# A change to a kernel

A Trainium2 kernel in raw Bass. Each change is traced through the code before it is run; then its result is given, and at the end why.

## The inputs

From the reference program:

~~~python
D_MODEL = 1024
BATCH = 1
SEQ = 128
DEPTH = 2
DEC_BATCH = 1
DEC_SEQ = 512
PAST_LEN = 128
GRID_W = 64
HEAD_DIM = 64
MLA_HEADS = 6
MLA_Q_LORA = 256
MLA_KV_LORA = 128
MLA_NOPE = 64
MLA_ROPE = 32
MLA_V = 64
NA_HEADS = 4
NA_WIN_ROWS = 8
NA_WIN_COLS = 16
GQA_HEADS = 6
GQA_KV_HEADS = 2
MIX_W = MLA_HEADS * MLA_V + NA_HEADS * HEAD_DIM + GQA_HEADS * HEAD_DIM
D_FF = -(-8 * D_MODEL // (3 * 256)) * 256
ROPE_THETA = 10000.0
Q_BLOCK = 128
EPS = 1e-6
NEG_INF = -1e30
OFF_CKV = MLA_Q_LORA
OFF_KROPE = OFF_CKV + MLA_KV_LORA
OFF_NA = OFF_KROPE + MLA_ROPE
OFF_GQA = OFF_NA + 3 * NA_HEADS * HEAD_DIM
OFF_GK = OFF_GQA + GQA_HEADS * HEAD_DIM
OFF_GV = OFF_GK + GQA_KV_HEADS * HEAD_DIM
IN_COLS = OFF_GV + GQA_KV_HEADS * HEAD_DIM
kernel_name = 'hybrid_mla_natten_gqa_diffusion_step'
~~~

The reference program's inputs, by name, type and shape:

~~~text
x_prompt: float32 [1, 128, 1024]
x_sample: float32 [1, 512, 1024]
cache_mla_ckv: float32 [1, 2, 128, 128]
cache_mla_krope: float32 [1, 2, 128, 32]
cache_na_k: float32 [1, 2, 128, 4, 64]
cache_na_v: float32 [1, 2, 128, 4, 64]
cache_gqa_k: float32 [1, 2, 128, 2, 64]
cache_gqa_v: float32 [1, 2, 128, 2, 64]
c: float32 [1, 1024]
c_ctx: float32 [1024]
w_ada: float32 [2, 1024, 6144]
b_ada: float32 [2, 6144]
norm_mix_g: float32 [2, 1024]
norm_ffn_g: float32 [2, 1024]
w_in: float32 [2, 1024, 1824]
mla_q_norm_g: float32 [2, 256]
mla_kv_norm_g: float32 [2, 128]
w_q_up: float32 [2, 256, 576]
w_kv_up: float32 [2, 128, 768]
na_rpb: float32 [2, 4, 15, 31]
gqa_q_norm_g: float32 [2, 64]
gqa_k_norm_g: float32 [2, 64]
w_out: float32 [2, 1024, 1024]
w_gate: float32 [2, 1024, 2816]
w_up: float32 [2, 1024, 2816]
w_down: float32 [2, 2816, 1024]
final_norm_g: float32 [1024]
~~~

## The kernel

This version passes the check below. Parts that the changes do not touch are left out, as marked.

~~~python
from contextlib import ExitStack
import concourse.bass as bass
from concourse import mybir
F32 = mybir.dt.float32
F32R = mybir.dt.float32r
ALU = mybir.AluOpType
ACT = mybir.ActivationFunctionType
AX = mybir.AxisListType
P = 128
DM = 1024
KD = DM // P
LAT, CTX, T = 512, 128, 640
HALF = T // 2
NT = T // P
DEPTH = 2
EPS = 1e-6
GRID_W, ROWS = 64, 8
OFF_CKV, OFF_KR, OFF_NA = 256, 384, 416
NA_Q, NA_K, NA_V = OFF_NA, OFF_NA + 256, OFF_NA + 512
OFF_G = OFF_NA + 768
G_K = OFF_G + 384
G_V = OFF_G + 512
IN_COLS = G_V + 128
IC = 8
ICW = IN_COLS // IC
QW = 576
FB = 2816 // 256
NADA = 48
ADA1 = 16
RING1, RING2, RING3 = 9, 4, 7
FIRST = list(range(ADA1))
REST = list(range(ADA1, NADA))
REST_AT = [0, 0, 5, 10, 15, 20, 24, 28, 32]
AHEAD = [list(range(NADA * b // FB, NADA * (b + 1) // FB)) for b in range(FB)]
KEYS = 768
WIN = 713
MLA_SCALE = 96.0 ** -0.5
HD_SCALE = 0.125
HEADS = [("na", h) for h in range(4)] + [("mla", h) for h in range(6)] + [("gqa", h) for h in range(6)]
PAIR_TILE = [3, 4, 0, 1, 2, 5, 6, 7]
NH = len(HEADS)
NP = NH // 2
UNITS = 5 * NH
TS = 5 * NH + NP
NA_M = [(0, 1), (0, 2), (1, 3), (2, 3)]
NA_OFF = [0, 256, 640, 1024]
NA_COLS = 1280
def na_range(m):
    if m == 4:
        return 0, 3
    ns = [n for n in range(4) if NA_M[n][0] <= m <= NA_M[n][1]]
    return ns[0], ns[-1]
def normaliser(g):
    na = HEADS[g][0] == "na"
    return {"pool": (0, 4) if na else (0, 1, 4), "act": (1, 2) if na else (2,), "dve": (3,)}
def normalised(engine, g):
    return sum(len(normaliser(h)[engine]) for h in range(g))
def key_slot(g):
    kind, h = HEADS[g]
    return (h // 3, h % 3 == 0) if kind == "gqa" else (g % 2, True)
def prep_steps(g):
    kind, h = HEADS[g]
    if kind == "mla":
        s = [("Qa", g), ("Qb", g), ("Ka", g), ("Kb", g)]
        if h < 2:
            s.append(("Kpe", g))
        return s
    return [("Ka", g), ("Qa", g), ("Qb", g)] if key_slot(g)[1] else [("Qa", g), ("Qb", g)]
def schedule():
    def prep(g):
        steps = [("BM", g)] if g < NH and HEADS[g][0] == "na" else []
        if g < NH:
            steps += [("C", g)] + [("M",) + s for s in prep_steps(g)]
        if g >= 1 and g % 2 == 1:
            steps += [("M", "Va", g - 1), ("M", "Vb", g - 1)] if HEADS[g - 1][0] == "mla" else [("V", g - 1)]
        return steps
    slots = 5 * NH + 7
    extra = [[] for _ in range(2 * slots)]
    def spread(steps, first, count, leave=()):
        places = [i for i in range(2 * count) if i not in leave]
        for n, st in enumerate(steps):
            extra[2 * first + places[n * len(places) // len(steps)]].append(st)
    for g in range(NH):
        spread(prep(g + 1), 5 * g, 5, (2, 3) if g % 2 else (9,))
    spread([("KR", t) for t in range(4)] + [("QR", t) for t in range(4)], 0, 15)
    spread([("GS", t) for t in range(NT)] + [("GR",)], 8, 16)
    spread([("WK",)], 6, 1)
    spread([("GZ", t) for t in range(NT)], 25, 18)
    order = [("BM", 0)]
    trans = []
    for g in range(NH):
        trans += [("T", g, m) for m in range(5)]
    for n in range(slots):
        if n < 5 * NH:
            order.append(("S", n // 5, n % 5))
        k = n - 6
        prompt = k >= 10 and k % 10 == 0
        if prompt:
            order += [("TP", k // 10 - 1), ("OL", k // 10 - 1)]
        order += extra[2 * n]
        if 0 <= k < len(trans):
            order.append(trans[k])
        if prompt:
            order.append(("OP", k // 10 - 1))
        for i in (1, 2):
            g = (n - i - 3) // 5
            if n >= i + 3 and (n - i - 3) % 5 == 0 and g < NH and i in normaliser(g)["act"]:
                order.append(("N", g, i))
        order += extra[2 * n + 1]
    return order
SCHED = schedule()
HEAD0 = [("M",) + s for s in prep_steps(0)]
MISC = [s[1:] for s in HEAD0 + SCHED if s[0] == "M"]
MISC_AT = {s: n for n, s in enumerate(MISC)}
NM = len(MISC)
T_AT = {s: n for n, s in enumerate([s for s in SCHED if s[0] in ("T", "TP")])}
S_AT = {s: n for n, s in enumerate([s for s in SCHED if s[0] == "S"])}
NV = 5
def kind_of_pair(pair):
    return HEADS[2 * pair][0]
def v_at(pair):
    return pair if pair < 2 else pair - 3
def last_t_of(g):
    return T_AT[("T", g, 4)]
def build(nc, a, out):
    ctx = ExitStack()
    with ctx:
        def sem(name):
            return ctx.enter_context(nc.semaphore(name))
        def sb(name, shape, dt=F32, scope=ctx):
            return scope.enter_context(nc.sbuf_tensor(name, shape, dt))
        x = sb("x", [P, KD, T])
        s0 = ExitStack()
        pT3 = sb("pT3", [P, 2, 512], F32R, s0)
        s0.close()
        ada_w = sb("ada_w", [P, 2, DM])
        mod = sb("mod", [P, DEPTH, NADA, 2])
        coef = sb("coef", [P, 2, KD, 2])
        rstd = sb("rstd", [P, T])
# ... lines 140 to 144 left out
        g8 = sb("g8", [P, 512])
        rope = sb("rope", [P, 4, 2, 96])
        mask = sb("mask", [P, NA_COLS // ROWS])
        ident = sb("ident", [P, P])
        ones = sb("ones", [P, P])
        stat = sb("stat", [P, NT, 10])
# ... lines 151 to 157 left out
        rsum = sb("rsum", [P, UNITS])
        rinv = sb("rinv", [P, UNITS])
# ... lines 160 to 207 left out
        V = sb("V", [P, 2, 2, 6, 192], F32R)
        K = sb("K", [P, 2, 2, KEYS], F32R)
        Q = sb("Q", [P, 2, 2, T], F32R)
        pT = sb("pT", [P, 2, 2, 512], F32R)
        probs = sb("probs", [P, 2, 4, T])
        probs_p = sb("probs_p", [P, 4, P])
        ztmp = sb("ztmp", [P, 512])
        wkv_raw = sb("wkv_raw", [P, KEYS])
        ps = ctx.enter_context(nc.psum_tensor("ps", [P, 8, 512], F32))
# ... lines 217 to 246 left out
        cstat = sem("cstat")
        cstat_ms = sem("cstat_ms")
        cstat_rms = sem("cstat_rms")
# ... lines 250 to 258 left out
        g_norm = sem("g_norm")
# ... lines 260 to 269 left out
        v_hi = sem("v_hi")
        v_ready = sem("v_ready")
        s_ready = sem("s_ready")
        biased = sem("biased")
        max_ready = sem("max_ready")
        exp_done = sem("exp_done")
        rinv_ready = sem("rinv_ready")
        p_ready = sem("p_ready")
        p2_ready = sem("p2_ready")
        p3_ready = sem("p3_ready")
        pT_ps = sem("pT_ps")
        pT_hi = sem("pT_hi")
        pT_ready = sem("pT_ready")
        pv_done = sem("pv_done")
# ... lines 284 to 299 left out
        mm_ready = sem("mm_ready")
        act_hi = sem("act_hi")
        act_ready = sem("act_ready")
        dve_own = sem("dve_own")
        dots = sem("dots")
        pool_own = sem("pool_own")
        act_own = sem("act_own")
        y_ready = sem("y_ready")
        passed_pe = sem("passed_pe")
        passed_sc = sem("passed_sc")
        passed_po = sem("passed_po")
        y_out = sem("y_out")
        XD = KD + FB * KD
        def settled(eng, passed):
            eng.sem_inc(passed, 1)
        block = ctx.enter_context(nc.Block())
        def v_slots(pair, q, t0, n):
            v = V[:, pair % 2, q, t0:t0 + n, :]
            return bass.AP(tensor=v.tensor, offset=v.offset, ap=[list(v.ap[0]), [192, n], [128, 2], [1, 64]])
        def v_sources(g, q):
            kind, h = HEADS[g]
            pair = g // 2
            res = []
            for slot in range(2):
                c0 = NA_V + 64 * (h + slot) if kind == "na" else G_V + 64 * ((h + slot) // 3)
                cc = 64 * (h + slot) if kind == "na" else 64 * ((h + slot) // 3)
                cache = vc_na if kind == "na" else vc_g
                d0 = 128 * slot
                res.append((V[:, pair % 2, q, 0:NT, d0:d0 + 64], z[:, 0:NT, c0:c0 + 64], V[:, pair % 2, 0, 0:NT, d0:d0 + 64]))
                res.append((V[:, pair % 2, q, 5, d0:d0 + 64], cache[:, cc:cc + 64], V[:, pair % 2, 0, 5, d0:d0 + 64]))
            return res
        def ring_of(l, t):
            if l:
                return RING3, t
            return (RING1, t) if t < ADA1 else (RING2, t - ADA1)
        def ada_slot(l, t):
            ring, n = ring_of(l, t)
            slot = n % ring
            if slot < 2:
                where = ada_w[:, slot]
            elif l:
                where = ada_wf[:, slot - 2]
            elif slot < RING2:
                where = ada_wq[:, slot - 2]
            else:
                where = ada_w1[:, slot - RING2]
            return where, ada_in[slot], 16 * (len(slot_users(l, t)) + 1), l * NADA + t
        def slot_users(l, t):
            slot = ring_of(l, t)[1] % ring_of(l, t)[0]
            tiles = [(m, u) for m in range(l + 1) for u in range(t if m == l else NADA)]
            return [(m, u) for m, u in tiles if ring_of(m, u)[1] % ring_of(m, u)[0] == slot]
        def pT_at(n, q, c0, c1):
            return pT3[:, q, c0:c1] if n % 3 == 2 else pT[:, n % 3, q, c0:c1]
        def in_flight(u, lag):
            return ([u - lag] if u >= lag else []) + (list(range(UNITS - lag, UNITS)) if u == UNITS - 1 else [])
        def reciprocals(ve, l, u):
            for w in in_flight(u, 2):
                ve.wait_ge(exp_done, l * UNITS + w + 1)
                ve.reciprocal(rinv[:, w:w + 1], rsum[:, w:w + 1]).then_inc(rinv_ready, 1)
                norm_unit(ve, "dve", l, w)
        def norm_unit(eng, who, l, u):
            g, i = u // 5, u % 5
            if i not in normaliser(g)[who]:
                return
            kind = HEADS[g][0]
            if i == 4:
                t = probs_p[:, g % 4, :]
            elif kind == "na":
                t = probs[:, g % 2, i, 0:(NA_M[i][1] - NA_M[i][0] + 2) * P]
            else:
                t = probs[:, g % 2, i, :]
            eng.wait_ge(rinv_ready, l * UNITS + u + 1)
            if who == "act":
                settled(eng, passed_sc)
                eng.activation(t, t, ACT.Copy, scale=rinv[:, u:u + 1]).then_inc(p2_ready, 1)
            elif who == "dve":
                eng.tensor_scalar(t, t, rinv[:, u:u + 1], None, ALU.mult).then_inc(p3_ready, 1)
            else:
                settled(eng, passed_po)
                eng.tensor_scalar(t, t, rinv[:, u:u + 1], None, ALU.mult).then_inc(p_ready, 1)
        @block.sync
        def _(sp):
            def ada_load(l, t):
                dst, arrived, _, _ = ada_slot(l, t)
                before = slot_users(l, t)
                if before:
                    m, u = before[-1]
                    sp.wait_ge(dots, 2 * (m * NADA + u + 1))
                sp.dma_start(dst, a["w_adaT"][l, t * P:(t + 1) * P, :]).then_inc(arrived, 16)
            def wi_load(l, c):
                if c >= 2:
                    sp.wait_ge(wi_ready, l * IC + c - 1)
                sp.dma_start(wi_raw[:, c % 2], a["w_in"][l, :, c * ICW:(c + 1) * ICW]
                             .rearrange("(k p) n -> p k n", p=P)).then_inc(wi_in[c % 2], 16)
            for l in range(DEPTH):
                if l == 0:
                    sp.dma_start(silu_c[:], a["cond"].unsqueeze(0).broadcast_to([P, 2, DM])).then_inc(cond_in, 16)
                    for t in FIRST:
                        ada_load(l, t)
# ... lines 399 to 471 left out
        def _(pe):
            def split_mm(dst, lh, ll, rh, rl, start, stop):
                pe.matmul(dst, lh, rh, start=start, stop=False, skip_group_check=True)
                pe.matmul(dst, lh, rl, start=False, stop=False, skip_group_check=True)
                return pe.matmul(dst, ll, rh, start=False, stop=stop, skip_group_check=True)
            def sum_squares(n):
                pe.wait_ge(acc_ready, n * (KD - 1))
                for j in range(2):
                    m = pe.matmul(ps[:, j, 0:HALF], ones[:], rstd[:, j * HALF:(j + 1) * HALF],
                                  start=True, stop=True, skip_group_check=True)
                m.then_inc(ss_done, 1)
            prev7 = [None]
            def take7(l):
                done, per_layer, n = prev7[0]
                pe.wait_ge(done, l * per_layer + n)
# ... lines 487 to 534 left out
            for l in range(DEPTH):
# ... lines 536 to 586 left out
                def flush(keep):
                    while len(pending) > keep:
                        pending.pop(0)()
                for s in SCHED:
# ... lines 591 to 620 left out
                    elif s[0] == "T":
                        _, g, mt = s
                        kind = HEADS[g][0]
                        n = T_AT[s]
                        if mt == 0:
                            pe.wait_ge(p_ready, l * normalised("pool", NH) + normalised("pool", g + 1) - 1)
                            pe.wait_ge(p2_ready, l * normalised("act", NH) + normalised("act", g + 1))
                            pe.wait_ge(p3_ready, l * NH + g + 1)
                        if n >= 2:
                            pe.wait_ge(pT_ready, l * TS + n - 1)
                        a0, a1 = na_range(mt) if kind == "na" else (0, 3)
                        for i in range(a0, a1 + 1):
                            if kind == "na":
                                m0, m1 = NA_M[i]
                                pos = (m1 - m0 + 1 if mt == 4 else mt - m0) * P
                            else:
                                pos = mt * P
                            m = pe.transpose(ps[:, 4 + n % 2, i * P:(i + 1) * P], probs[:, g % 2, i, pos:pos + P], ident[:])
                        m.then_inc(pT_ps, 1)
                        flush(1)
                        def pv(g=g, mt=mt, n=n, a0=a0, a1=a1):
                            pair, slot = g // 2, g % 2
                            if slot == 0 and mt == 0:
                                if kind_of_pair(pair) == "mla":
                                    pe.wait_ge(misc_done, l * NM + MISC_AT[("Vb", 2 * pair)] + 1)
                                else:
                                    pe.wait_ge(v_ready, l * NV + v_at(pair) + 1)
                                if pair > 0:
                                    pe.wait_ge(o_ready, l * 2 * NP + 2 * pair - 1)
                            pe.wait_ge(pT_ready, l * TS + n + 1)
                            vt = 5 if mt == 4 else mt
                            c0, c1 = a0 * P, (a1 + 1) * P
                            lh, ll = (V[:, pair % 2, q, vt, 64 * slot:64 * slot + P] for q in range(2))
                            m = split_mm(ps[:, 6, c0:c1], lh, ll, pT_at(n, 0, c0, c1), pT_at(n, 1, c0, c1),
                                         slot == 0 and mt == 0, False)
                            m.then_inc(pv_done, 1)
                        pending.append(pv)
                    elif s[0] == "TP":
                        pair = s[1]
                        n = T_AT[s]
                        pe.wait_ge(p_ready, l * normalised("pool", NH) + normalised("pool", 2 * pair + 2))
                        pe.wait_ge(pT_ready, l * TS + n - 1)
                        for slot in range(2):
                            m = pe.transpose(ps[:, 4 + n % 2, slot * P:(slot + 1) * P], probs_p[:, (2 * pair + slot) % 4, :], ident[:])
                        m.then_inc(pT_ps, 1)
                        flush(1)
                        def pvp(pair=pair, n=n):
                            pe.wait_ge(pT_ready, l * TS + n + 1)
                            take7(l)
                            for slot in range(2):
                                lh, ll = (V[:, pair % 2, q, 4, 64 * slot:64 * slot + P] for q in range(2))
                                c0, c1 = slot * P, (slot + 1) * P
                                m = split_mm(ps[:, 7, 0:P], lh, ll, pT_at(n, 0, c0, c1), pT_at(n, 1, c0, c1),
                                             slot == 0, slot == 1)
                            m.then_inc(pv_done, 1)
                            prev7[0] = (o_ready, 2 * NP, 2 * pair + 2)
                        pending.append(pvp)
# ... lines 678 to 709 left out
                    def down(o, j, hf_):
                        cols = slice(hf_ * HALF, (hf_ + 1) * HALF)
                        return split_mm(ps[:, 2 * (o % 4) + hf_, 0:HALF], dw[:, 0, j, o * P:(o + 1) * P],
                                        dw[:, 1, j, o * P:(o + 1) * P], act[:, j, 0, cols], act[:, j, 1, cols],
                                        j == 0, j == 1)
# ... lines 715 to 739 left out
        def _(sc):
            def square(n, x_first, k):
                sc.wait_ge(x_done, x_first + k)
                if k >= 2:
                    sc.wait_ge(acc_ready, n * (KD - 1) + max(1, k - 2))
                sc.activation(sq[:, k % 2], x[:, k], ACT.Square).then_inc(sq_ready, 1)
            def rms(n):
                sc.wait_ge(ms_ready, n)
                sc.activation(rstd[:], rstd[:], ACT.Sqrt).then_inc(rms_ready, 1)
            def modulated(l, nrm):
                base = l * 2 * KD + nrm * KD
                sc.wait_ge(coef_done, l * 2 + nrm + 1)
                for k in range(KD):
                    sc.wait_ge(tn_ready, base + k + 1)
                    for q, (c0, c1) in enumerate(((0, LAT), (LAT, T))):
                        i = sc.activation(hT[:, k, 0, c0:c1], tn[:, k % 2, c0:c1], ACT.Identity,
                                          bias=mod[:, l, 24 * nrm + k, q:q + 1], scale=coef[:, nrm, k, q:q + 1])
                    i.then_inc(h_hi, 1)
            def cached_keys(l, g):
                kind, h = HEADS[g]
                gb, (kb, new_keys) = g % 2, key_slot(g)
                if g >= 2:
                    sc.wait_ge(s_ready, l * UNITS + 5 * (g - 1))
                if kind == "na":
                    sc.activation(K[:, kb, 0, LAT:640], kc_na[:, h, :], ACT.Copy).then_inc(kc_hi, 1)
                elif kind == "gqa" and new_keys:
                    sc.activation(K[:, kb, 0, LAT:640], kc_g[:, h // 3, :], ACT.Copy).then_inc(kc_hi, 1)
                elif kind == "mla" and h < 2:
                    sc.activation(K[64:96, kb, 0, LAT:640], kc_pe[64:96, :], ACT.Copy).then_inc(kc_hi, 1)
# ... lines 769 to 822 left out
            for l in range(DEPTH):
# ... lines 824 to 834 left out
                def wi_split(c):
                    sc.wait_ge(wi_in[c % 2], 16 * (l * (IC // 2) + c // 2 + 1))
                    if c >= 2:
                        sc.wait_ge(z_ps, l * IC * NT + (c - 1) * NT)
                    sc.activation(wi[:, c % 2, 0], wi_raw[:, c % 2], ACT.Copy).then_inc(wi_hi, 1)
# ... lines 840 to 880 left out
                for n in range(2 * NT):
                    t, j = n // 2, n % 2
                    sc.wait_ge(qm_ps, l * 2 * NT + n + 1)
                    sc.activation(qm[:, t, j * 288:(j + 1) * 288], ps[:, 4 + n % 3, 0:288], ACT.Copy).then_inc(qm_done, 1)
                sc.wait_ge(qm_ps, l * 2 * NT + 2 * NT)
                sc.wait_ge(wq_ready, l + 1)
                sc.wait_ge(vz_done, l + 1)
                for s in SCHED:
# ... lines 889 to 891 left out
                    elif s[0] in ("T", "TP"):
# ... lines 893 to 895 left out
                        else:
                            a0, a1 = na_range(s[2]) if HEADS[s[1]][0] == "na" else (0, 3)
                            c0, c1 = a0 * P, (a1 + 1) * P
                        sc.wait_ge(pT_ps, l * TS + n + 1)
                        if n >= 3:
                            sc.wait_ge(pv_done, l * TS + n - 2)
                        sc.activation(pT_at(n, 0, c0, c1), ps[:, 4 + n % 2, c0:c1], ACT.Copy).then_inc(pT_hi, 1)
                    elif s[0] == "OL":
                        sc.wait_ge(pv_done, l * TS + T_AT[("TP", s[1])])
                        sc.activation(hT[:, PAIR_TILE[s[1]], 0, 0:LAT], ps[:, 6, :], ACT.Copy).then_inc(o_hi, 1)
                    elif s[0] == "OP":
                        sc.wait_ge(pv_done, l * TS + T_AT[("TP", s[1])] + 1)
                        sc.activation(hT[:, PAIR_TILE[s[1]], 0, LAT:T], ps[:, 7, 0:P], ACT.Copy).then_inc(o_hi, 1)
                    elif s[0] == "N":
                        norm_unit(sc, "act", l, 5 * s[1] + s[2])
                    elif s[0] == "C":
                        cached_keys(l, s[1])
                    elif s[0] == "M":
                        misc_hi_part(l, *s[1:])
                    elif s[0] == "WK":
                        sc.wait_ge(wkv_in, 16 * l + 16)
                        settled(sc, passed_sc)
                        sc.activation(wkv[:, 0], wkv_raw[:], ACT.Copy).then_inc(wqk_hi, 1)
                        sc.activation(ckvT[:, 0, LAT:640], kc_mla[:], ACT.Copy).then_inc(wqk_hi, 1)
                    elif s[0] == "GS":
                        t = s[1]
                        if t:
                            sc.wait_ge(gstat, l * NT + t)
                        sc.activation(ztmp[:], z[:, t, OFF_G:G_V], ACT.Square).then_inc(gsq, 1)
                    elif s[0] == "GR":
                        sc.wait_ge(cstat_ms, 2 * l + 2)
                        sc.activation(stat[:, :, 2:10], stat[:, :, 2:10], ACT.Sqrt).then_inc(cstat_rms, 1)
                    elif s[0] == "V":
                        g = s[1]
# ... lines 930 to 942 left out
                def gw_split(b):
                    sc.wait_ge(gw_in, 32 * (l * FB + b) + 32)
                    for w in range(2):
                        sc.activation(gw[:, w, 0], gw_raw[:, w], ACT.Copy).then_inc(gw_hi, 1)
# ... lines 947 to 978 left out
        def _(ve):
            def f(t):
                return t.bitcast(F32)
            def lo(dst, src, hi):
                return ve.tensor_tensor(dst, src, f(hi), ALU.subtract)
# ... lines 984 to 997 left out
            def ada_bias(l, t0, t1):
                ve.wait_ge(dots, 2 * (l * NADA + t1))
                ve.tensor_tensor(mod[:, l, t0:t1, :], mod[:, l, t0:t1, :],
                                 b_ada[:, l, t0:t1].unsqueeze(2).broadcast_to([P, t1 - t0, 2]), ALU.add).then_inc(ada_done, 1)
            def coefs(l, nrm):
                t0 = 24 * nrm + 8
                ve.wait_ge(ada_done, 2 * l + nrm + 1)
                ve.scalar_tensor_tensor(out=coef[:, nrm], in0=mod[:, l, t0:t0 + KD, :], scalar=1.0,
                                        in1=norm_g[:, l, nrm, :].unsqueeze(2).broadcast_to([P, KD, 2]),
                                        op0=ALU.add, op1=ALU.mult).then_inc(coef_done, 1)
            def add_square(n, sq_n, k):
                ve.wait_ge(sq_ready, sq_n * KD + k + 1)
                if k == 1:
                    ve.tensor_tensor(rstd[:], sq[:, 0], sq[:, 1], ALU.add).then_inc(acc_ready, 1)
                elif k >= 2:
                    ve.wait_ge(acc_ready, n * (KD - 1) + k - 1)
                    ve.tensor_tensor(rstd[:], rstd[:], sq[:, k % 2], ALU.add).then_inc(acc_ready, 1)
            def mean_square(n, summed, count):
                ve.wait_ge(summed, count)
                ve.tensor_scalar(rstd[:].rearrange("p (a b) -> p a b", a=2), ps[:, 0:2, 0:HALF], 1.0 / DM, EPS,
                                 ALU.mult, ALU.add).then_inc(ms_ready, 1)
                ve.wait_ge(rms_ready, n)
                ve.reciprocal(rstd[:], rstd[:]).then_inc(rstd_ready, 1)
# ... lines 1021 to 1036 left out
            def residual(l, y, o, banks, part):
                ve.wait_ge(y_ps, y)
                for hf_, c0, c1, q in ((0, 0, HALF, 0), (1, HALF, LAT, 0), (1, LAT, T, 1)):
                    s0 = c0 - hf_ * HALF
                    i = ve.scalar_tensor_tensor(out=x[:, o, c0:c1], in0=ps[:, banks + hf_, s0:s0 + c1 - c0],
                                                scalar=mod[:, l, part * KD + o, q:q + 1], in1=x[:, o, c0:c1],
                                                op0=ALU.mult, op1=ALU.add)
                i.then_inc(x_done, 1)
            def cached_keys(l, g):
                kind, h = HEADS[g]
                gb, (kb, new_keys) = g % 2, key_slot(g)
                if kind == "na":
                    n, src, r = g, kc_na[0:64, h, :], slice(0, 64)
                elif kind == "gqa" and new_keys:
                    n, src, r = 6 + kb, kc_g[0:64, h // 3, :], slice(0, 64)
                elif kind == "mla" and h < 2:
                    n, src, r = g, kc_pe[64:96, :], slice(64, 96)
                else:
                    return
                ve.wait_ge(kc_hi, l * 8 + n + 1)
                if kind == "gqa" or kind == "na" and h < 2:
                    ve.memset(K[64:P, kb, 1, :].bitcast(F32), 0.0)
                lo(K[r, kb, 1, LAT:640], src, K[r, kb, 0, LAT:640])
# ... lines 1060 to 1090 left out
            for l in range(DEPTH):
# ... lines 1092 to 1099 left out
                def wi_split(c):
                    ve.wait_ge(wi_hi, l * IC + c + 1)
                    lo(wi[:, c % 2, 1], wi_raw[:, c % 2], wi[:, c % 2, 0]).then_inc(wi_ready, 1)
# ... lines 1103 to 1151 left out
                for s in SCHED:
                    if s[0] == "S":
# ... lines 1154 to 1156 left out
                        bk = 2 * (u % 2)
                        ve.wait_ge(s_ready, l * UNITS + u + 1)
                        if i == 4:
                            src = ps[:, bk, 0:P]
# ... lines 1161 to 1169 left out
                            src = ps[:, bk:bk + 2, 0:HALF]
                        ve.tensor_reduce(negmax[:, u:u + 1], src, AX.XY if len(src.shape) == 3 else AX.X, ALU.max,
                                         negate=True).then_inc(max_ready, 1)
                        reciprocals(ve, l, u)
                    elif s[0] in ("T", "TP"):
                        n = T_AT[s]
                        if s[0] == "TP":
                            c0, c1 = 0, 2 * P
                        else:
                            a0, a1 = na_range(s[2]) if HEADS[s[1]][0] == "na" else (0, 3)
                            c0, c1 = a0 * P, (a1 + 1) * P
                        ve.wait_ge(pT_hi, l * TS + n + 1)
                        lo(pT_at(n, 1, c0, c1), ps[:, 4 + n % 2, c0:c1], pT_at(n, 0, c0, c1)).then_inc(pT_ready, 1)
                    elif s[0] in ("OL", "OP"):
                        o = PAIR_TILE[s[1]]
                        part, bank, c0, c1 = (0, 6, 0, LAT) if s[0] == "OL" else (1, 7, LAT, T)
                        ve.wait_ge(o_hi, l * 2 * NP + 2 * s[1] + part + 1)
                        lo(hT[:, o, 1, c0:c1], ps[:, bank, 0:c1 - c0], hT[:, o, 0, c0:c1]).then_inc(o_ready, 1)
                    elif s[0] == "C":
                        cached_keys(l, s[1])
                    elif s[0] == "M":
                        misc_lo_part(l, *s[1:])
                    elif s[0] == "WK":
                        ve.wait_ge(wqk_hi, 3 * l + 3)
                        lo(wkv[:, 1], wkv_raw[:], wkv[:, 0])
                        lo(ckvT[:, 1, LAT:640], kc_mla[:], ckvT[:, 0, LAT:640]).then_inc(wkv_ready, 1)
                    elif s[0] == "GS":
                        t = s[1]
                        ve.wait_ge(gsq, l * NT + t + 1)
                        ve.tensor_reduce(stat[:, t, 2:10], ztmp[:].rearrange("p (h d) -> p h d", h=8), AX.X, ALU.add).then_inc(gstat, 1)
                    elif s[0] == "GR":
                        ve.wait_ge(gstat, l * NT + NT)
                        ve.tensor_scalar(stat[:, :, 2:10], stat[:, :, 2:10], 1.0 / 64, EPS, ALU.mult, ALU.add).then_inc(cstat_ms, 1)
                    elif s[0] == "V":
                        g = s[1]
                        ve.wait_ge(v_hi, l * NV + v_at(g // 2) + 1)
                        for dst, src, hi in v_sources(g, 1):
                            i = lo(dst, src, hi)
                        i.then_inc(v_ready, 1)
                    elif s[0] == "GZ":
                        t = s[1]
                        zg = z[:, t, OFF_G:G_V].rearrange("p (h d) -> p h d", h=8)
                        if t == 0:
                            ve.wait_ge(cstat_rms, 2 * l + 2)
                            ve.reciprocal(stat[:, :, 2:10], stat[:, :, 2:10]).then_inc(cstat, 1)
                            ve.wait_ge(cstat, 2 * l + 2)
                        ve.tensor_tensor(zg, zg, stat[:, t, 2:10].unsqueeze(2).broadcast_to([P, 8, 64]), ALU.mult).then_inc(dve_own, 1)
                        ve.wait_ge(dve_own, l * NT + t + 1)
                        ve.tensor_tensor(z[:, t, OFF_G:G_V], z[:, t, OFF_G:G_V], g8[:], ALU.mult).then_inc(g_norm, 1)
                for o in range(KD):
                    ve.wait_ge(wo_hi, l * KD + o + 1)
                    lo(wo[:, o % 2, 1], wo_raw[:, o % 2], wo[:, o % 2, 0]).then_inc(wo_ready, 1)
                    if o >= 1:
                        residual(l, l * XD + o, o - 1, 2 + 2 * ((o - 1) % 3), 2)
                    if o >= 4:
                        add_square(l, 2 * l + 1, o - 3)
                def gate_lo(b):
                    ve.wait_ge(gw_hi, 2 * (l * FB + b) + 1)
                    lo(gw[:, 0, 1], gw_raw[:, 0], gw[:, 0, 0]).then_inc(gate_ready, 1)
                def up_lo(b):
                    ve.wait_ge(gw_hi, 2 * (l * FB + b) + 2)
                    lo(gw[:, 1, 1], gw_raw[:, 1], gw[:, 1, 0]).then_inc(up_ready, 1)
                def down_lo(b):
                    ve.wait_ge(dw_hi, l * FB + b + 1)
                    lo(dw[:, 1], dw_raw[:], dw[:, 0]).then_inc(dw_ready, 1)
                gate_lo(0)
                add_square(l, 2 * l + 1, 5)
# ... lines 1237 to 1246 left out
                    def gated(j, hf_):
                        ve.wait_ge(sl_ready, base + 2 * j + hf_ + 1)
                        ve.wait_ge(gu_ps, base * 2 + 4 * j + 2 + hf_ + 1)
                        ve.wait_ge(act_ready, base + (hf_ + 1 if j else 0) + 1)
                        ve.tensor_tensor(mm[:, hf_], sl[:, hf_], ps[:, 4 * j + 2 + hf_, 0:HALF], ALU.mult).then_inc(mm_ready, 1)
                    def act_lo(j, hf_):
                        ve.wait_ge(act_hi, base + 2 * j + hf_ + 1)
                        cols = slice(hf_ * HALF, (hf_ + 1) * HALF)
                        lo(act[:, j, 1, cols], mm[:, hf_], act[:, j, 0, cols]).then_inc(act_ready, 1)
# ... lines 1256 to 1288 left out
        def _(po):
            def rotate(own, n, d, view, cos, sin, tmp):
                w = d // 4
                halves = view.rearrange("p h (a b w) -> p h a b w", a=2, b=2)
                s4 = sin.rearrange("p (a b w) -> p a b w", a=2, b=2)
                t4 = tmp.rearrange("p h (a b w) -> p h a b w", a=2, b=2)
                for b in range(2):
                    po.tensor_tensor(t4[:, :, :, b, :], halves[:, :, :, 1 - b, :],
                                     s4[:, :, b, :].unsqueeze(1).broadcast_to([P, n, 2, w]), ALU.mult).then_inc(pool_own, 1)
                po.wait_ge(pool_own, own + 2)
                po.tensor_tensor(view, view, cos.unsqueeze(1).broadcast_to([P, n, d]), ALU.mult).then_inc(pool_own, 1)
                po.wait_ge(pool_own, own + 3)
                return po.tensor_tensor(view, view, tmp, ALU.add)
            OWN = 3 * 12
            po.memset(ones[:], 1.0).then_inc(ones_set, 1)
            def modulated(base, n):
                po.wait_ge(rstd_ready, n)
                for k in range(KD):
                    if k >= 2:
                        po.wait_ge(hf_ready, base + k - 1)
                        po.wait_ge(h_hi, base + k - 1)
                    po.tensor_tensor(tn[:, k % 2], x[:, k], rstd[:], ALU.mult).then_inc(tn_ready, 1)
            def window(l, h):
                v = a["rpb"][l, h, :]
                src = bass.AP(tensor=v.tensor, offset=v.offset, ap=[[15, 16], [1, 8], [1, WIN]])
                po.dma_start(win[:, 0:WIN], src).then_inc(win_in, 16)
            for l in range(DEPTH):
# ... lines 1316 to 1324 left out
                for s in SCHED:
                    if s[0] == "BM":
# ... lines 1327 to 1342 left out
                        if h + 1 < 4:
                            po.wait_ge(bias_ready, l * 4 + h + 1)
                            window(l, h + 1)
                    elif s[0] in ("KR", "QR"):
                        t = s[1]
                        if t == 0 and s[0] == "KR":
                            po.wait_ge(kv_out, l * 64 + 64)
                        if t == 0 and s[0] == "QR":
                            po.wait_ge(qm_done, l * 2 * NT + 2 * NT)
                        if turned:
                            po.wait_ge(q_roped, l * 8 + turned)
                        if s[0] == "KR":
                            n, view = 1, z[:, t, OFF_KR:OFF_NA].unsqueeze(1)
                        else:
                            n, view = 6, qm[:, t, :].rearrange("p (h d) -> p h d", h=6)[:, :, 64:96]
                        tmp = rstd[:, 0:32 * n].rearrange("p (h d) -> p h d", h=n)
                        rotate(l * OWN + 3 * turned, n, 32, view, rope[:, t, 0, 64:96], rope[:, t, 1, 64:96],
                               tmp).then_inc(q_roped, 1)
                        turned += 1
                    elif s[0] == "S":
                        for u in in_flight(S_AT[s], 2):
                            norm_unit(po, "pool", l, u)
                    elif s[0] == "GZ" and s[1] < 4:
                        t = s[1]
                        po.wait_ge(g_norm, l * NT + t + 1)
                        view = z[:, t, OFF_G:G_V].rearrange("p (h d) -> p h d", h=8)
                        tmp = ztmp[:].rearrange("p (h d) -> p h d", h=8)
                        if t:
                            po.wait_ge(g_roped, l * 4 + t)
                        rotate(l * OWN + 24 + 3 * t, 8, 64, view, rope[:, t, 0, 0:64], rope[:, t, 1, 0:64], tmp).then_inc(g_roped, 1)
                        po.wait_ge(g_roped, l * 4 + t + 1)
                modulated(l * 2 * KD + KD, 2 * l + 2)
def constants():
# ... lines 1376 to 1378 left out
    def table(d):
        ax = d // 2
        inv = np.float32(10000.0) ** (-np.arange(0, ax, 2, dtype=np.float32) / np.float32(ax))
        ar, ac = row[:, None] * inv, col[:, None] * inv
        ang = np.concatenate([ar, ar, ac, ac], axis=-1).astype(np.float32)
        sign = np.repeat(np.array([-1, 1, -1, 1], np.float32), d // 4)
        return np.cos(ang), np.sin(ang) * sign
# ... lines 1386 to 1396 left out
    return rope, mask, np.eye(P, dtype=np.float32)
def kernel(**inputs):
# ... lines 1399 to 1402 left out
    rope, mask, ident = constants()
# ... lines 1404 to 1407 left out
    arrays = {
# ... lines 1409 to 1415 left out
        "g8": np.concatenate([np.tile(g["gqa_q_norm_g"], (1, 6)), np.tile(g["gqa_k_norm_g"], (1, 2))], 1),
# ... lines 1417 to 1431 left out
    a = {k: nc.dram_tensor("in_" + k, v.shape, F32, kind="ExternalInput").ap() for k, v in arrays.items()}
    o = {k: nc.dram_tensor("out_" + k, s, F32, kind="ExternalOutput").ap() for k, s in outs.items()}
# ... lines 1434 to 1442 left out
~~~

## The check

Each version is built for the chip and then run in the instruction-level simulator with its race detector on. The run must end, and the outputs must be finite and agree with the reference within bounds. A version can fail by a data race, a semaphore race, a deadlock, NaN or inf, wrong values, a read of memory that it has not written, or a refusal by the build. The simulator fills memory that was never written with NaN and refuses most reads of bytes that still belong to an earlier tile.

## Change 1, to the kernel above

~~~diff
--- before.py
+++ after.py
@@ -50,11 +50,6 @@
         return 0, 3
     ns = [n for n in range(4) if NA_M[n][0] <= m <= NA_M[n][1]]
     return ns[0], ns[-1]
-def normaliser(g):
-    na = HEADS[g][0] == "na"
-    return {"pool": (0, 4) if na else (0, 1, 4), "act": (1, 2) if na else (2,), "dve": (3,)}
-def normalised(engine, g):
-    return sum(len(normaliser(h)[engine]) for h in range(g))
 def key_slot(g):
     kind, h = HEADS[g]
     return (h // 3, h % 3 == 0) if kind == "gqa" else (g % 2, True)
@@ -96,16 +91,16 @@
         k = n - 6
         prompt = k >= 10 and k % 10 == 0
         if prompt:
-            order += [("TP", k // 10 - 1), ("OL", k // 10 - 1)]
+            order.append(("TP", k // 10 - 1))
+        if n >= 12 and n % 10 == 2:
+            order.append(("RI", n // 10 - 1))
         order += extra[2 * n]
         if 0 <= k < len(trans):
             order.append(trans[k])
+        if n >= 14 and n % 10 == 4:
+            order.append(("RB", n // 10 - 1))
         if prompt:
-            order.append(("OP", k // 10 - 1))
-        for i in (1, 2):
-            g = (n - i - 3) // 5
-            if n >= i + 3 and (n - i - 3) % 5 == 0 and g < NH and i in normaliser(g)["act"]:
-                order.append(("N", g, i))
+            order += [("OS", k // 10 - 1), ("OL", k // 10 - 1), ("OP", k // 10 - 1)]
         order += extra[2 * n + 1]
     return order
 SCHED = schedule()
@@ -132,6 +127,8 @@
         x = sb("x", [P, KD, T])
         s0 = ExitStack()
         pT3 = sb("pT3", [P, 2, 512], F32R, s0)
+        rwide = sb("rwide", [P, 5, P], F32, s0)
+        rope_t = sb("rope_t", [P, 6 * 32], F32, s0)
         s0.close()
         ada_w = sb("ada_w", [P, 2, DM])
         mod = sb("mod", [P, DEPTH, NADA, 2])
@@ -274,9 +271,10 @@
         max_ready = sem("max_ready")
         exp_done = sem("exp_done")
         rinv_ready = sem("rinv_ready")
-        p_ready = sem("p_ready")
-        p2_ready = sem("p2_ready")
-        p3_ready = sem("p3_ready")
+        rwide_ready = sem("rwide_ready")
+        rb_ready = sem("rb_ready")
+        rT_ready = sem("rT_ready")
+        o_scaled = sem("o_scaled")
         pT_ps = sem("pT_ps")
         pT_hi = sem("pT_hi")
         pT_ready = sem("pT_ready")
@@ -300,7 +298,7 @@
         mm_ready = sem("mm_ready")
         act_hi = sem("act_hi")
         act_ready = sem("act_ready")
-        dve_own = sem("dve_own")
+        gz_scaled = sem("gz_scaled")
         dots = sem("dots")
         pool_own = sem("pool_own")
         act_own = sem("act_own")
@@ -352,31 +350,14 @@
             return pT3[:, q, c0:c1] if n % 3 == 2 else pT[:, n % 3, q, c0:c1]
         def in_flight(u, lag):
             return ([u - lag] if u >= lag else []) + (list(range(UNITS - lag, UNITS)) if u == UNITS - 1 else [])
-        def reciprocals(ve, l, u):
-            for w in in_flight(u, 2):
-                ve.wait_ge(exp_done, l * UNITS + w + 1)
-                ve.reciprocal(rinv[:, w:w + 1], rsum[:, w:w + 1]).then_inc(rinv_ready, 1)
-                norm_unit(ve, "dve", l, w)
-        def norm_unit(eng, who, l, u):
-            g, i = u // 5, u % 5
-            if i not in normaliser(g)[who]:
-                return
-            kind = HEADS[g][0]
-            if i == 4:
-                t = probs_p[:, g % 4, :]
-            elif kind == "na":
-                t = probs[:, g % 2, i, 0:(NA_M[i][1] - NA_M[i][0] + 2) * P]
-            else:
-                t = probs[:, g % 2, i, :]
-            eng.wait_ge(rinv_ready, l * UNITS + u + 1)
-            if who == "act":
-                settled(eng, passed_sc)
-                eng.activation(t, t, ACT.Copy, scale=rinv[:, u:u + 1]).then_inc(p2_ready, 1)
-            elif who == "dve":
-                eng.tensor_scalar(t, t, rinv[:, u:u + 1], None, ALU.mult).then_inc(p3_ready, 1)
-            else:
-                settled(eng, passed_po)
-                eng.tensor_scalar(t, t, rinv[:, u:u + 1], None, ALU.mult).then_inc(p_ready, 1)
+        def rinv_tiles(pair):
+            if pair == 0:
+                return ps[:, 1, :].rearrange("p (t q) -> p t q", t=4)
+            return ps[:, 0:4, HALF:HALF + P]
+        def rinv_prompt(pair):
+            if pair == 0:
+                return ps[:, 3, 0:P].rearrange("p (t q) -> p t q", t=2)
+            return ps[:, 0:2, HALF + P:512]
         @block.sync
         def _(sp):
             def ada_load(l, t):
@@ -480,6 +461,8 @@
                     m = pe.matmul(ps[:, j, 0:HALF], ones[:], rstd[:, j * HALF:(j + 1) * HALF],
                                   start=True, stop=True, skip_group_check=True)
                 m.then_inc(ss_done, 1)
+            def spread_rinv(dst, i, q0, q1):
+                return pe.matmul(dst, rwide[:, i], ident[:, q0:q1], start=True, stop=True, skip_group_check=True)
             prev7 = [None]
             def take7(l):
                 done, per_layer, n = prev7[0]
@@ -623,9 +606,7 @@
                         kind = HEADS[g][0]
                         n = T_AT[s]
                         if mt == 0:
-                            pe.wait_ge(p_ready, l * normalised("pool", NH) + normalised("pool", g + 1) - 1)
-                            pe.wait_ge(p2_ready, l * normalised("act", NH) + normalised("act", g + 1))
-                            pe.wait_ge(p3_ready, l * NH + g + 1)
+                            pe.wait_ge(exp_done, l * UNITS + 5 * g + 4)
                         if n >= 2:
                             pe.wait_ge(pT_ready, l * TS + n - 1)
                         a0, a1 = na_range(mt) if kind == "na" else (0, 3)
@@ -655,10 +636,19 @@
                                          slot == 0 and mt == 0, False)
                             m.then_inc(pv_done, 1)
                         pending.append(pv)
+                    elif s[0] == "RB":
+                        pair = s[1]
+                        pe.wait_ge(rwide_ready, l * NP + pair + 1)
+                        pe.wait_ge(rT_ready, l * NP + pair)
+                        for i in range(4):
+                            spread_rinv(rinv_tiles(pair)[:, i], i, 0, P)
+                        for i in range(2):
+                            m = spread_rinv(rinv_prompt(pair)[:, i], 4, 64 * i, 64 * i + 64)
+                        m.then_inc(rb_ready, 1)
                     elif s[0] == "TP":
                         pair = s[1]
                         n = T_AT[s]
-                        pe.wait_ge(p_ready, l * normalised("pool", NH) + normalised("pool", 2 * pair + 2))
+                        pe.wait_ge(exp_done, l * UNITS + 10 * pair + 10)
                         pe.wait_ge(pT_ready, l * TS + n - 1)
                         for slot in range(2):
                             m = pe.transpose(ps[:, 4 + n % 2, slot * P:(slot + 1) * P], probs_p[:, (2 * pair + slot) % 4, :], ident[:])
@@ -900,14 +890,18 @@
                         if n >= 3:
                             sc.wait_ge(pv_done, l * TS + n - 2)
                         sc.activation(pT_at(n, 0, c0, c1), ps[:, 4 + n % 2, c0:c1], ACT.Copy).then_inc(pT_hi, 1)
+                    elif s[0] == "RB":
+                        sc.wait_ge(rb_ready, l * NP + s[1] + 1)
+                        sc.wait_ge(o_scaled, l * 2 * NP + 2 * s[1])
+                        sc.activation(rstd[:, 0:LAT].rearrange("p (t q) -> p t q", t=4), rinv_tiles(s[1]), ACT.Copy)
+                        sc.activation(rstd[:, LAT:T].rearrange("p (t q) -> p t q", t=2), rinv_prompt(s[1]),
+                                      ACT.Copy).then_inc(rT_ready, 1)
                     elif s[0] == "OL":
-                        sc.wait_ge(pv_done, l * TS + T_AT[("TP", s[1])])
+                        sc.wait_ge(o_scaled, l * 2 * NP + 2 * s[1] + 1)
                         sc.activation(hT[:, PAIR_TILE[s[1]], 0, 0:LAT], ps[:, 6, :], ACT.Copy).then_inc(o_hi, 1)
                     elif s[0] == "OP":
-                        sc.wait_ge(pv_done, l * TS + T_AT[("TP", s[1])] + 1)
+                        sc.wait_ge(o_scaled, l * 2 * NP + 2 * s[1] + 2)
                         sc.activation(hT[:, PAIR_TILE[s[1]], 0, LAT:T], ps[:, 7, 0:P], ACT.Copy).then_inc(o_hi, 1)
-                    elif s[0] == "N":
-                        norm_unit(sc, "act", l, 5 * s[1] + s[2])
                     elif s[0] == "C":
                         cached_keys(l, s[1])
                     elif s[0] == "M":
@@ -1170,7 +1164,6 @@
                             src = ps[:, bk:bk + 2, 0:HALF]
                         ve.tensor_reduce(negmax[:, u:u + 1], src, AX.XY if len(src.shape) == 3 else AX.X, ALU.max,
                                          negate=True).then_inc(max_ready, 1)
-                        reciprocals(ve, l, u)
                     elif s[0] in ("T", "TP"):
                         n = T_AT[s]
                         if s[0] == "TP":
@@ -1180,6 +1173,15 @@
                             c0, c1 = a0 * P, (a1 + 1) * P
                         ve.wait_ge(pT_hi, l * TS + n + 1)
                         lo(pT_at(n, 1, c0, c1), ps[:, 4 + n % 2, c0:c1], pT_at(n, 0, c0, c1)).then_inc(pT_ready, 1)
+                    elif s[0] == "RI":
+                        ve.wait_ge(exp_done, l * UNITS + 10 * s[1] + 10)
+                        ve.reciprocal(rinv[:, 10 * s[1]:10 * s[1] + 10], rsum[:, 10 * s[1]:10 * s[1] + 10]).then_inc(rinv_ready, 1)
+                    elif s[0] == "OS":
+                        ve.wait_ge(pv_done, l * TS + T_AT[("TP", s[1])])
+                        ve.wait_ge(rT_ready, l * NP + s[1] + 1)
+                        ve.tensor_tensor(ps[:, 6, :], ps[:, 6, :], rstd[:, 0:LAT], ALU.mult).then_inc(o_scaled, 1)
+                        ve.wait_ge(pv_done, l * TS + T_AT[("TP", s[1])] + 1)
+                        ve.tensor_tensor(ps[:, 7, 0:P], ps[:, 7, 0:P], rstd[:, LAT:T], ALU.mult).then_inc(o_scaled, 1)
                     elif s[0] in ("OL", "OP"):
                         o = PAIR_TILE[s[1]]
                         part, bank, c0, c1 = (0, 6, 0, LAT) if s[0] == "OL" else (1, 7, LAT, T)
@@ -1200,22 +1202,9 @@
                     elif s[0] == "GR":
                         ve.wait_ge(gstat, l * NT + NT)
                         ve.tensor_scalar(stat[:, :, 2:10], stat[:, :, 2:10], 1.0 / 64, EPS, ALU.mult, ALU.add).then_inc(cstat_ms, 1)
-                    elif s[0] == "V":
-                        g = s[1]
-                        ve.wait_ge(v_hi, l * NV + v_at(g // 2) + 1)
-                        for dst, src, hi in v_sources(g, 1):
-                            i = lo(dst, src, hi)
-                        i.then_inc(v_ready, 1)
-                    elif s[0] == "GZ":
-                        t = s[1]
-                        zg = z[:, t, OFF_G:G_V].rearrange("p (h d) -> p h d", h=8)
-                        if t == 0:
-                            ve.wait_ge(cstat_rms, 2 * l + 2)
-                            ve.reciprocal(stat[:, :, 2:10], stat[:, :, 2:10]).then_inc(cstat, 1)
-                            ve.wait_ge(cstat, 2 * l + 2)
-                        ve.tensor_tensor(zg, zg, stat[:, t, 2:10].unsqueeze(2).broadcast_to([P, 8, 64]), ALU.mult).then_inc(dve_own, 1)
-                        ve.wait_ge(dve_own, l * NT + t + 1)
-                        ve.tensor_tensor(z[:, t, OFF_G:G_V], z[:, t, OFF_G:G_V], g8[:], ALU.mult).then_inc(g_norm, 1)
+                    elif s[0] == "GZ" and s[1] == 0:
+                        ve.wait_ge(cstat_rms, 2 * l + 2)
+                        ve.reciprocal(stat[:, :, 2:10], stat[:, :, 2:10]).then_inc(cstat, 1)
                 for o in range(KD):
                     ve.wait_ge(wo_hi, l * KD + o + 1)
                     lo(wo[:, o % 2, 1], wo_raw[:, o % 2], wo[:, o % 2, 0]).then_inc(wo_ready, 1)
@@ -1346,6 +1335,8 @@
                     elif s[0] in ("KR", "QR"):
                         t = s[1]
                         if t == 0 and s[0] == "KR":
+                            if l == 0:
+                                po.wait_ge(dots, 2 * NADA)
                             po.wait_ge(kv_out, l * 64 + 64)
                         if t == 0 and s[0] == "QR":
                             po.wait_ge(qm_done, l * 2 * NT + 2 * NT)
@@ -1355,15 +1346,32 @@
                             n, view = 1, z[:, t, OFF_KR:OFF_NA].unsqueeze(1)
                         else:
                             n, view = 6, qm[:, t, :].rearrange("p (h d) -> p h d", h=6)[:, :, 64:96]
-                        tmp = rstd[:, 0:32 * n].rearrange("p (h d) -> p h d", h=n)
+                        tmp = rope_t[:, 0:32 * n].rearrange("p (h d) -> p h d", h=n)
                         rotate(l * OWN + 3 * turned, n, 32, view, rope[:, t, 0, 64:96], rope[:, t, 1, 64:96],
                                tmp).then_inc(q_roped, 1)
                         turned += 1
-                    elif s[0] == "S":
-                        for u in in_flight(S_AT[s], 2):
-                            norm_unit(po, "pool", l, u)
-                    elif s[0] == "GZ" and s[1] < 4:
+                    elif s[0] == "V":
+                        g = s[1]
+                        po.wait_ge(v_hi, l * NV + v_at(g // 2) + 1)
+                        for dst, src, hi in v_sources(g, 1):
+                            i = po.tensor_tensor(dst, src, hi.bitcast(F32), ALU.subtract)
+                        i.then_inc(v_ready, 1)
+                    elif s[0] == "RI":
+                        pair = s[1]
+                        po.wait_ge(rinv_ready, l * NP + pair + 1)
+                        po.wait_ge(o_scaled, l * 2 * NP + 2 * pair)
+                        of_heads = rinv[:, 10 * pair:10 * pair + 10].rearrange("p (h i) -> p i h", h=2)
+                        po.tensor_copy(rwide[:].rearrange("p i (h d) -> p i h d", h=2),
+                                       of_heads.unsqueeze(3).broadcast_to([P, 5, 2, 64])).then_inc(rwide_ready, 1)
+                    elif s[0] == "GZ":
                         t = s[1]
+                        zg = z[:, t, OFF_G:G_V].rearrange("p (h d) -> p h d", h=8)
+                        po.wait_ge(cstat, 2 * l + 2)
+                        po.tensor_tensor(zg, zg, stat[:, t, 2:10].unsqueeze(2).broadcast_to([P, 8, 64]), ALU.mult).then_inc(gz_scaled, 1)
+                        po.wait_ge(gz_scaled, l * NT + t + 1)
+                        po.tensor_tensor(z[:, t, OFF_G:G_V], z[:, t, OFF_G:G_V], g8[:], ALU.mult).then_inc(g_norm, 1)
+                        if t == 4:
+                            continue
                         po.wait_ge(g_norm, l * NT + t + 1)
                         view = z[:, t, OFF_G:G_V].rearrange("p (h d) -> p h d", h=8)
                         tmp = ztmp[:].rearrange("p (h d) -> p h d", h=8)
~~~

### Trace

1. Hunks in order.
- `normaliser` and `normalised` are removed.
- `schedule()` drops `N`, adds `RI` (n=12,22..82), `RB` (n=14..84) and `OS`, and moves `OL` behind the T step.
- `rwide` (2560 B) and `rope_t` (768 B) are added in scope `s0`.
- Semaphores: `p_ready`, `p2_ready`, `p3_ready` and `dve_own` go. `rwide_ready`, `rb_ready`, `rT_ready`, `o_scaled` and `gz_scaled` come.
- `rinv_tiles` and `rinv_prompt` are PSUM views in banks 0 to 3.
- PE: T and TP wait on `exp_done`; RB matmuls are new.
- ACT: RB copies PSUM to `rstd`; OL and OP wait on `o_scaled`.
- DVE: `RI` takes ten reciprocals, `OS` scales banks 6 and 7, and the V and GZ work leaves, except one reciprocal.
- Pool: a `dots` wait, `rope_t` as temporary, V low parts, the RI broadcast, and GZ.

2. Space and aliasing. `pT3` takes 4096 B, `rwide` ends at 6656 and `rope_t` at 7424. `ada_w` is 8192 B, so the new tensors lie in its second slot. Do layer 0 loads or dot products still use it? The schedule's first KR is at n=0, where `po.wait_ge(dots, 2 * NADA)` waits for 96, which covers all 48 layer-0 tiles. RI first writes `rwide` at n=12, later on the same queue. In layer 1 `kv_out` at 128 stands before the first write. The sync lines that start layer-1 loads are left out; RB of pair 7 comes before the last `o_ready`, and `pT3` in slot 0 needs a guard at least that late. No printed line shows a fault here.

3. Arithmetic of the broadcast. `of_heads` gives column 10*pair+5h+i, and `rwide[k,i,64h+d]` holds that value. `pe.matmul(dst, rwide[:, i], ident[:, q0:q1])` gives dst[64h+d,q] = rinv of query q in head h. V's lhs slice starts at `64 * slot`, with head 0 on partitions 0-63 and head 1 on 64-127, so the factors meet the right rows. Prompt queries come in two pieces of 64 columns. Scaling after PV equals scaling before it. The values agree.

4. Can a stale `rwide` be read? Pool waits `rinv_ready` at pair+1, then `o_scaled` at 2*pair. For pair 1 that is 2: OS(0) is complete, hence `rT_ready` 1, hence `rb_ready` 1. PE waits `rwide_ready` 2. Both directions are ordered. In layer 1, pair 0, the values are 9, 16 and 9; 16 means all of layer 0.

5. `rstd`. ACT overwrites it after `rb_ready` and `o_scaled` 2*pair. OS waits `rT_ready`, raised by the second ACT copy; ACT is strict FIFO. Pool no longer uses `rstd` as temporary. Its normalisation reads precede the h and z work. The later `add_square` is on DVE behind OP's `o_hi` wait, and ACT raises `o_hi` only after waiting for OS's `o_scaled`. This buffer holds.

6. Deadlock around n=16. PE runs TP(0), then T(2,0), which pops pv(1,4); OP(0), still in slot 16, pops pvp. DVE blocks in OS(0) for `pv_done` 11 and ACT blocks at OL/OP. S(17) would need the exp of unit 15, whose scores DVE has already reduced at S(15). The exponentials' body is left out, but the old OP waited for the same `pv_done` 11 in slot 16. T(2,1) has n=12 and needs `pT_ready` 11, which TP's low part gives before OS. No cycle appears. Prep extras skip slot 16 through `(2, 3)`. In the last group, RI, RB and OS of pair 7 lie at 82, 84 and 86, inside 87 slots.

7. OS legality and banks 6 and 7. DVE reads one PSUM operand and one SBUF operand and writes fp32 to PSUM, which is allowed. `o_scaled` 2*pair+1 then admits ACT, `o_hi` admits DVE's low part, and `o_ready` admits PE. Within these banks every handover has a wait.

8. Moved work on Pool. V waits `v_hi`, so ACT has already read the same sources. Its operands are all SBUF. V(0) sits in slots 0-4 and pv(0,0) needs it at n=7. GZ waits `cstat`. `g8` was read by DVE with no load wait between that reciprocal and the read, so its arrival wait stands earlier on DVE and `cstat` carries it. `gz_scaled` l*5+t+1 separates the two multiplies and `g_norm` separates the rotation. Skipping t=4 skips only the rotation.

9. PSUM for pair 0. The probabilities of an NA unit reach (3-1+2)*128=512 columns, one whole bank, and S takes `bk = 2 * (u % 2)`, thus 0 or 2. RB(0) writes banks 1 and 3. The NA source lines are partly left out; this choice fits them. S(20) later writes bank 1, but ACT's RB(0) copy precedes the exps of units 16 to 19 on its queue. This pair closes.

10. PSUM for pairs 1 to 7. `return ps[:, 0:4, HALF:HALF + P]` is columns 320..447 of banks 0,1,2,3, and the prompt is columns 448..511 of banks 0,1. Scores occupy `ps[:, bk:bk + 2, 0:HALF]`, so the bytes are disjoint. Are the engines kept apart per bank? The Trainium skill's PSUM page says accesses by two different engines to one bank and quadrant at once raise a collision even at disjoint columns, with wrong reads or dropped writes.

11. Trace n=24. S(24) puts scores in bank 0 and raises `s_ready` to 25. DVE then runs `ve.tensor_reduce(negmax[:, u:u + 1], src` on bank 0. PE continues to T, which needs only an earlier `pT_ready`, then RB(1): `rwide_ready` 2 (from exps of units 0..19, RI at n=22) and `rT_ready` 1 (from slot 14). Neither covers the reduce of unit 24, nor the max or exp reads of unit 23 in banks 2 and 3. RB's matmuls write banks 0 to 3 on all partitions. No printed wait orders them with those reads.

12. The other side. ACT's RB copy reads all four banks after `rb_ready`. PE's S(25) writes banks 2 and 3 without waiting for `rT_ready`, and DVE may still reduce unit 24 in bank 0. Same bank, all quadrants, two engines, no edge. The pattern recurs for pairs 2 to 6 while scores remain.

13. Weighing. Values, counts, deadlock, space and the moved work hold. The fault on the printed lines is the bank sharing of RB with live score banks from pair 1 on, first met at n=24 in layer 0. Byte ranges are disjoint, so a check by address alone would let it through; the check's wording counts bank conflicts as races. The forecast is a data race through a PSUM bank conflict, with real doubt.

Verdict before the run: it fails with a data race (chance of passing: 50 in 100).

### Result

The version failed with a data race.

~~~text
PsumBankConflict: PSUM bank conflict (core 0): Activation READ(ps) and the earlier PE WRITE(ps) both use PSUM bank 2, partitions 0-31, and nothing orders them: the earlier instruction is PE instruction #1360 and engine Activation is only synchronized with PE instructions through #1349.
Prior Instruction I-2056 :  PE Matmult out=[dt.float32@ps_set+1344:[[4096, 128], [1, 128]]] in=[dt.float32@ident_set:[[128, 128], [1, 128]], dt.float32@rwide_set+256:[[640, 128], [1, 128]]] start_tensor_calc=True stop_tensor_calc=True tile_size=(128, 128) tile_position=(0, 0) 
Current Instruction I-7978 : ACT Activation wait:S[max_ready]>=24 out=[dt.float32@probs_set+1920:[[5120, 128], [1, 640]], dt.float32@rsum_set+23:[[80, 128], [1, 1]]] in=[dt.float32@ps_set+1024:[[4096, 128], [512, 2], [1, 320]], dt.float32@negmax_set+23:[[80, 128], [1, 1]], 1, 0] func=ActivationFunctionType.Exp  update:S[exp_done]++1
~~~

## Trying a fix

Steps 10 to 12 found it: PE #1360, RB(1) writing `ps_set+1344` (bank 2, column 320), and unit 23's exponential, `max_ready` 24, share bank 2. RB needs banks outside prompt unit 24's bank 0, finished exponentials before its writes, and its copy finished before S(25).

~~~diff
--- before.py
+++ after.py
@@ -352,11 +352,7 @@
             return ([u - lag] if u >= lag else []) + (list(range(UNITS - lag, UNITS)) if u == UNITS - 1 else [])
         def rinv_tiles(pair):
-            if pair == 0:
-                return ps[:, 1, :].rearrange("p (t q) -> p t q", t=4)
-            return ps[:, 0:4, HALF:HALF + P]
+            return ps[:, 1, :].rearrange("p (t q) -> p t q", t=4)
         def rinv_prompt(pair):
-            if pair == 0:
-                return ps[:, 3, 0:P].rearrange("p (t q) -> p t q", t=2)
-            return ps[:, 0:2, HALF + P:512]
+            return ps[:, 3, 0:P].rearrange("p (t q) -> p t q", t=2)
         @block.sync
         def _(sp):
@@ -640,5 +636,5 @@
                         pair = s[1]
                         pe.wait_ge(rwide_ready, l * NP + pair + 1)
-                        pe.wait_ge(rT_ready, l * NP + pair)
+                        pe.wait_ge(exp_done, l * UNITS + min(10 * pair + 14, UNITS))
                         for i in range(4):
                             spread_rinv(rinv_tiles(pair)[:, i], i, 0, P)
@@ -646,4 +642,5 @@
                             m = spread_rinv(rinv_prompt(pair)[:, i], 4, 64 * i, 64 * i + 64)
                         m.then_inc(rb_ready, 1)
+                        pe.wait_ge(rT_ready, l * NP + pair + 1)
                     elif s[0] == "TP":
                         pair = s[1]
~~~

Banks 1 and 3 are idle once unit 10*pair+13 is exponentiated, because unit 10*pair+14 is a prompt unit in bank 0. The final wait holds S(25) behind the copy. The cap at 80 keeps pair 7 satisfiable. The message puts the exponential of unit 23 before ACT's RB copy, since `rb_ready` would otherwise order it, so no cycle appears. Left-out lines for layer 1's reuse of `ada_w` remain the main risk. Chance of passing: 80 in 100.

The patched version passed the check.

The run confirms that ordered use of banks 1 and 3 passes; the patched version was not run on a chip. The patch cures the fault. It gives up an overlap: PE now stands after every RB until ACT's copy raises `rT_ready`, and RB now also waits for the exponential of unit 10*pair+13, except for pair 7, where the cap leaves the count at 80. For pair 0, both waits likely order more than the one-bank NA scores need. That, and the idle state of banks 1 and 3 there, rests on left-out score lines. No run tested the hunks apart, and the reuse of `ada_w` in layer 1 passed without being shown by printed lines.

## Why change 1 failed

Accesses by two engines to one PSUM bank and quadrant need an order even where their columns are disjoint; the Trainium skill's PSUM page says so, and the message applies it. Before the change no RB step existed: the factors were applied to `probs` and `probs_p` in SBUF, so this extra PE output never met live scores. A chip would be exposed too: that page reports `PSUM_COLLISION` and wrong data in the read. Whether the accesses coincide was not tested.

The trace in hindsight. The forecast was right. Step 11 decided it, naming "the max or exp reads of unit 23 in banks 2 and 3". At least these two details are wrong, and neither changes the forecast. Step 8 puts the need of pv(0,0) at n=7, but by the printed `flush(1)` calls T(0,0) at n=6 queues it, T(0,1) at n=7 keeps it, and T(0,2) at n=8 runs it; V(0) is early enough either way. Step 13 says that the check's wording counts bank conflicts as races, but the printed check does not mention banks; only the result shows it. Step 9 (placement of the exps and the NA source), step 12 (PE's S waits), step 5 (Pool's normalisation reads) and the `g8` argument in step 8 rest partly on left-out lines. The reverse direction in step 12 was not reported; the patched version holds PE's S(25) back with the wait on `rT_ready` after RB, and keeps ACT's copy away from DVE's reduce of unit 24 by leaving bank 0. The `ada_w` doubt of step 2 is unconfirmed on the printed lines, but the patched version keeps that aliasing and passes the check.

To carry over. When a change places new matmul output in spare columns of a PSUM bank that other engines still use, check that every access by another engine to the same bank and quadrant is ordered with it, before or after, and not only the accesses to the same bytes.
